# A change to a kernel

A Trainium2 kernel in Tile. Each change is traced through the code before it is run; then its result is given, and at the end why.

## The inputs

From the reference program:

~~~python
D_MODEL = 1024
BATCH = 1
SEQ = 1024
DEPTH = 1
PLE_DIM = 256
HEAD_DIM = 64
FOX_HEADS = 8
SB_HEADS = 8
FOX_WIDTH = FOX_HEADS * HEAD_DIM
SB_WIDTH = SB_HEADS * HEAD_DIM
D_FF = 2816
Q_BLOCK = 128
EPS = 1e-6
FORGET_BIAS_INIT = 2.0
IN_SIZES = (FOX_WIDTH, FOX_WIDTH, FOX_WIDTH, FOX_HEADS, SB_WIDTH, SB_WIDTH, SB_WIDTH, D_MODEL, D_MODEL)
IN_WIDTH = 3 * FOX_WIDTH + FOX_HEADS + 3 * SB_WIDTH + 2 * D_MODEL
kernel_name = "hybrid_fox_stickbreak_macaron_ple"
_drawn_inputs = setup_inputs
def setup_inputs(seed: int = 0) -> dict:
    key = jax.random.key(seed)
    ks = jax.random.split(key, 24)
    def w(k, shape, fan_in):
        return jax.random.normal(k, shape, jnp.float32) * (fan_in ** -0.5)
    def gain(k, shape):
        return 1.0 + 0.05 * jax.random.normal(k, shape, jnp.float32)
    L = DEPTH
    return {
        "x": jax.random.normal(ks[0], (BATCH, SEQ, D_MODEL), jnp.float32),
        "p": jax.random.normal(ks[1], (DEPTH, BATCH, SEQ, PLE_DIM), jnp.float32),
        "ffn1_norm": gain(ks[2], (L, D_MODEL)),
        "ffn1_w_gate": w(ks[3], (L, D_MODEL, D_FF), D_MODEL),
        "ffn1_w_up": w(ks[4], (L, D_MODEL, D_FF), D_MODEL),
        "ffn1_w_down": w(ks[5], (L, D_FF, D_MODEL), D_FF),
        "mix_norm": gain(ks[6], (L, D_MODEL)),
        "w_in": w(ks[7], (L, D_MODEL, IN_WIDTH), D_MODEL),
        "forget_bias": FORGET_BIAS_INIT + 0.1 * jax.random.normal(ks[8], (L, FOX_HEADS), jnp.float32),
        "q_norm": gain(ks[9], (L, HEAD_DIM)),
        "k_norm": gain(ks[10], (L, HEAD_DIM)),
        "w_branch_fox": w(ks[11], (L, FOX_WIDTH, D_MODEL), FOX_WIDTH),
        "w_branch_sb": w(ks[12], (L, SB_WIDTH, D_MODEL), SB_WIDTH),
        "w_out": w(ks[13], (L, D_MODEL, D_MODEL), D_MODEL),
        "ffn2_norm": gain(ks[14], (L, D_MODEL)),
        "ffn2_w_gate": w(ks[15], (L, D_MODEL, D_FF), D_MODEL),
        "ffn2_w_up": w(ks[16], (L, D_MODEL, D_FF), D_MODEL),
        "ffn2_w_down": w(ks[17], (L, D_FF, D_MODEL), D_FF),
        "ple_norm": gain(ks[18], (L, D_MODEL)),
        "w_ple_gate": w(ks[19], (L, D_MODEL, D_MODEL), D_MODEL),
        "w_ple_proj": w(ks[20], (L, PLE_DIM, D_MODEL), PLE_DIM),
    }
def setup_inputs(seed=0):
    import zlib
    import numpy as np
    out = dict(_drawn_inputs(seed))
    spreads = {}
    factors = {'ffn1_norm': 2.688,
     'forget_bias': 33.536,
     'q_norm': 7.221,
     'k_norm': 7.121,
     'ffn2_norm': 3.37,
     'ple_norm': 56.208}
    for name, (base, spread) in spreads.items():
        noise = np.random.default_rng([zlib.crc32(name.encode()), seed]).standard_normal(out[name].shape)
        drawn = base * np.exp(spread * noise) if base else spread * noise
        out[name] = __import__('jax').numpy.asarray(drawn.astype(out[name].dtype))
    for name, factor in factors.items():
        out[name] = (out[name] * factor).astype(out[name].dtype)
    return out
~~~

## The kernel

This version passes the check below. Parts that the changes do not touch are left out, as marked.

~~~python
from contextlib import ExitStack
from itertools import chain as seq, islice
import types
import concourse.bass as bass
import concourse.tile as tile
from concourse import mybir
from concourse._compat import with_exitstack
from concourse.masks import make_identity
F32 = mybir.dt.float32
F32R = mybir.dt.float32r
BF16 = mybir.dt.bfloat16
AF = mybir.ActivationFunctionType
# ... lines 13 to 15 left out
P = 128
S = 1024
D = 1024
FF = 2816
KD = D // P
NT = S // P
NF = FF // 256
HD = 64
NH = 8
EPS = 1e-6
# ... lines 26 to 37 left out
):
    nc = tc.nc
    cp = ctx.enter_context(tc.tile_pool(name="const", bufs=1))
    st = ctx.enter_context(tc.tile_pool(name="stats", bufs=4))
    sb = ctx.enter_context(tc.tile_pool(name="sb", bufs=2))
    pp = ctx.enter_context(tc.tile_pool(name="pp", bufs=2, space=bass.MemoryType.PSUM))
    dp = ctx.enter_context(tc.tile_pool(name="dram", bufs=1, space=bass.MemoryType.DRAM))
# ... lines 45 to 48 left out
    def slot(tag, shape, dt=F32):
        pad = -shape[-1] % 16
        t = sb.tile([*shape[:-1], shape[-1] + pad], dt, tag=tag, bufs=BUFS[tag], name=nm(tag))
        return t[:, :, :shape[-1]] if pad else t
    def stat(shape, tag, bufs=4):
        return st.tile(shape, F32, tag=tag, bufs=bufs, name=nm(tag))
    ring = [0, 0, 0]
    def bank(tag):
        return pp.tile([P, 512], F32, tag=tag, bufs=PSUM[tag], name=nm("ps"))
# ... lines 58 to 63 left out
    last = {}
    manual = [False]
    def pe(ins):
        order("pe", ins)
# ... lines 68 to 71 left out
        last[key] = ins
    def f(ap):
        return ap.bitcast(F32)
    def run(steps):
        for _ in steps:
            pass
    def weave(steps, side):
        done = 0
        for _ in steps:
# ... lines 81 to 84 left out
    def split(hi, lo, src, eng_hi, eng_lo, ordered=False):
# ... lines 86 to 92 left out
    def wraw_load(pieces, nk, n, tag="RAW"):
        raw = slot(tag, [P, nk, n])
        c = 0
        for src in pieces:
# ... lines 97 to 100 left out
    def wsplit(raw, nk, n, tags=("WH", "WL"), eng_lo=nc.gpsimd):
# ... lines 102 to 107 left out
    def wlow(raw, hi, nk, n, tag, eng_lo=nc.gpsimd):
# ... lines 109 to 130 left out
    ones1 = cp.tile([P, 1], F32, name="ones1")
    nc.vector.memset(ones1[:], 1.0)
    gains = cp.tile([P, 4, KD], F32, name="gains")
    for i, gain in enumerate((ffn1_norm, mix_norm, ffn2_norm, ple_norm)):
        nc.scalar.dma_start(gains[:, i, :], gain[0])
    xd = dp.tile([KD, P, S], F32, name="x_mid")
    pd = dp.tile([KD, P, S], F32, name="p_proj")
    yd = dp.tile([8, 2, P, S], F32, name="y_pairs")
# ... lines 139 to 192 stand in the diff
    def load_res(X, src, half, b):
        nc.sync.dma_start(X[half][:, 4 * b:4 * b + 4, :], src[4 * b:4 * b + 4, :, half * 512:half * 512 + 512].rearrange("k p n -> p k n"))
# ... lines 195 to 227 stand in the diff
            norm_sq(N[0], t)
# ... lines 229 to 276 stand in the diff
        eng.tensor_add(s12[:, 0, :], g1[:, 1, :], g2[:, 1, :])
        eng.tensor_sub(s12[:, 1, :], s12[:, 0, :], g1[:, 0, :])
        eng.tensor_sub(s34[:, 0, :], g1[:, 0, :], g1[:, 1, :])
        eng.tensor_sub(s34[:, 1, :], g2[:, 0, :], s12[:, 1, :])
# ... lines 281 to 283 left out
    def make_down(wdown, hid, chunks, scale, sum_tags):
        D_ = {}
        OP = {}
        A_ = {}
# ... lines 288 to 312 left out
        def load_hid(c, i, held=None):
            raw = A_[c, i] = []
# ... lines 315 to 330 left out
        def prep(c, i):
            wt = D_[c, *((0, 0), (1, 0), ("t2",), ("t1",), (1, 1), (0, 1), (1, 0))[i]]
            for which, src in ((1, wt), (0, A_.pop((c, i), ()))):
                k = 0
                for s in src:
                    k = operand(c, i, which, k, s)
            if c + 1 < len(chunks):
                if i == 3:
                    wd_block(c + 1, 0, 0, ("WH", "WH"))
                    wd_block(c + 1, 1, 0, (("RAW", "RAW"), ("WL", "WL"))[(c + 1) % 2])
                elif i == 5:
                    wd_block(c + 1, 0, 1, ("T", "T"))
                    wd_block(c + 1, 1, 1, ("T", "T"))
            if c and i < 2 or i in (3, 4):
                wd_sums(c, (1, 2, None, 3, 4)[i])
        def product(c, i, X):
            g = 0 if i in (0, 2, 5, 6) else 1
            fresh = i in (0, 1, 3)
            if fresh:
                groups[g] = [bank(t) for t in (("sc", "sc", "sc", "av"), ("pt", "pf", "pt", "pf"))[g]]
            act, wt = OP.pop((c, i))
            nk = chunks[c][1] - chunks[c][0]
            half, d = PR[i][2]
            def matmuls(t):
                n = 0
                for a, b in ((0, 0), (0, 1), (1, 0)):
                    for k in range(nk):
                        pe(nc.tensor.matmul(groups[g][t][:], wt[:, b, k, t * P:(t + 1) * P], act[:, a, k, :], start=(fresh and n == 0), stop=(i in (6, 1, 4) and n == 3 * nk - 1), skip_group_check=True))
                        n += 1
            def evict(t):
                xs = X[half][:, d * 4 + t, :]
                if scale == 1.0:
                    nc.vector.tensor_add(xs, groups[g][t][:], xs)
                else:
                    nc.vector.scalar_tensor_tensor(xs, groups[g][t][:], scale, xs, ALU.mult, ALU.add)
# ... lines 366 to 372 stand in the diff
        return seqn + [(n, 1), (n - 1, 4), (n, 2), (n, 6), (n, 5), (n, 7), (n - 1, 3), (n, 3), (n, 4)]
    def make_up(N, src, nm_, tags, first_fn, first_done=None, over=None):
        B = {}
        W, hls, E = {}, {}, {}
        turns = {"hl": 0}
        def load(n):
            W[n] = {"r": [slot(t, [P, 4, 256]) for t in tags["raw"].get(n, (("WH", "WH"), ("KH", "KL"))[n % 2])]}
            for kh in range(2):
                nc.sync.dma_start(W[n]["r"][kh][:], src(n)[:, 4 * kh:4 * kh + 4, :])
        def part(n, m):
            r = W[n]["r"]
            one, two = slice(0, P), slice(P, 256)
            if m in (6, 7):
                return W[n]["s"][:, 7 - m]
# ... lines 387 to 407 stand in the diff
            W[n]["s"] = slot(tags["sum"].get(n, "RAW"), [P, 2, 4, P])
            a11, a21, a22, s3, s2 = part(n, 1), part(n, 5), part(n, 4), part(n, 7), part(n, 6)
            eng.tensor_sub(s3, a11, a21)
            eng.tensor_add(a21, a21, a22)
            eng.tensor_sub(s2, a21, a11)
        def last_sum(n, eng=nc.gpsimd):
            eng.tensor_sub(part(n, 2), part(n, 2), part(n, 6))
        def prep(n, m, eng=nc.vector):
            if m == (2 if n == 3 else 1) and n > 2:
# ... lines 417 to 423 stand in the diff
                last_sum(n)
            if m == 3:
                if n + 2 < nm_:
                    load(n + 2)
# ... lines 428 to 510 stand in the diff
                for q in range(4):
                    combo_s(q, 7)
            elif s == 2:
                last_sum(1, nc.vector)
                last_sum(2, nc.vector)
            if 1 < s < 6:
# ... lines 517 to 523 stand in the diff
        LA = 4
        nm_ = 2 * NF
        seqn = up_order(nm_)
        U = make_up(N, lambda n: wsrc[n % 2][:, :, n // 2 * 256:n // 2 * 256 + 256], nm_, tags, AF.Silu)
        E = U.E
        def evict(n, m, ps):
            up, j = n % 2, n // 2
            if m == 1:
                E[n] = [slot(t, [P, 2, 512]) for t in (("GF", "RN"), ("Y", "Y"))[up]]
            e1, e2 = E[n]
# ... lines 534 to 567 left out
        with tc.manual_schedule():
            U.evict = evict
            entry(U)
            for s, (n, m) in enumerate(seqn):
# ... lines 572 to 575 left out
                if n % 2 and m == (4 if n == 1 else 3) and n < nm_ - 1:
                    hidden_sums(n, ("PT", "PT"))
                if s + LA < len(seqn):
                    if seqn[s + LA] == (nm_ - 2, 3):
                        down.wd_block(0, 0, 0, ("WH", "WH"))
                        down.load_hid(0, 0)
                if (n, m) == (nm_ - 1, 7):
                    down.wd_block(0, 1, 0, ("RAW", "RAW"))
                    down.load_hid(0, 1)
                    down.prep(0, 0)
                elif (n, m) == (nm_ - 1, 3):
# ... lines 587 to 593 stand in the diff
            load_resid(0)
            steps = [(c, i) for c in range(len(down.chunks)) for i in range(7)]
            for s, (c, i) in enumerate(steps):
                if s and s + 2 < len(steps):
                    down.load_hid(*steps[s + 2])
                if s != 1 and s + 1 < len(steps):
                    down.prep(*steps[s + 1])
                matmuls, evict_down = down.product(c, i, X)
# ... lines 602 to 613 left out
                final = c == len(down.chunks) - 1
# ... lines 615 to 623 left out
    def wload_nat(w, cols, tags=(("WH", "WL"), ("WH", "WL")), eng_lo=nc.gpsimd):
# ... lines 625 to 628 left out
    hT = []
# ... lines 630 to 663 left out
    def v_units(col, extra, cell, new_bank=fill_bank):
        n = 256 + extra
        add_load(cell, lambda: mix_nat([(col, col + n)], NAT))
        def unit(t):
# ... lines 668 to 673 left out
            src = ps[:, :256].rearrange("p (h d) -> p h d", h=4)
# ... lines 675 to 678 left out
    def fox_qk_units(pair, cell, tags=NAT, sq_tag="PT", new_bank=fill_bank):
        add_load(cell, lambda: mix_nat([(FQ + pair * P, FQ + pair * P + P), (FK + pair * P, FK + pair * P + P)], tags))
        def unit(t):
# ... lines 682 to 689 left out
            src = ps[:, :256].rearrange("p (s h d) -> p s h d", s=2, h=2)
# ... lines 691 to 703 left out
    def fill_stacks(stacks, ps, cs, gain=None):
        Q, KH, KL = stacks
# ... lines 706 to 712 left out
        for dst, src in ((Q[a, cs], KH[a, cs]), (Q[b, cs], KL[a, cs]), (KH[a, cs], KH[b, cs]), (KL[a, cs], KL[b, cs])):
# ... lines 714 to 751 left out
    def p_units(d, pT, new_bank):
        cell = {}
        add_load(cell, lambda: wload([kp(w_ple_proj[0])[:, :, d * 512:d * 512 + 512]], 2, 512))
        def fetch():
            weights(cell, 1)
            for k in range(2):
                pT[k] = slot("RAW", [P, S])
                nc.sync.dma_start(pT[k][:], p[0, 0, k * P:(k + 1) * P, :])
            return
            yield
# ... lines 762 to 785 left out
    def forget_logs(wk):
# ... lines 787 to 791 left out
        e, d, s, s2, acc = (wk[:, i, :] for i in range(5))
        nc.scalar.activation(e, y, AF.Abs)
        nc.scalar.activation(e, e, AF.Exp, scale=-1.0)
# ... lines 795 to 814 left out
        ps = [bank("sc"), bank("sc")]
# ... lines 816 to 828 left out
    def pop(upto=None):
        n = 1 + (len(pend) > 5)
        while pend and (n if upto is None else pend[0][:2] <= upto):
            pend.pop(0)[2]()
            n -= 1
# ... lines 834 to 837 left out
    def scores(step, fill):
        step["pr"] = []
        Q, KH, KL = step["st"]["st"]
        fox = step["fox"]
        def row(i):
# ... lines 843 to 845 left out
            T = slot("T", [P, S])
# ... lines 847 to 900 left out
    def apply(step, fill):
# ... lines 902 to 904 left out
        av = bank("av")
        pts = {}
        def transposes(kpair):
# ... lines 908 to 915 left out
            pt = slot("PT", [P, 2, 512], F32R)
            high = nc.scalar.copy(pt[:, 0, :width], ps[:, :width])
# ... lines 918 to 920 left out
            def low():
                ins = nc.vector.tensor_sub(pt[:, 1, :width], ps[:, :width], f(pt[:, 0, :width]))
                if not step["fox"]:
                    order("dve", ins)
            return low
        def values(kpair):
            pt = pts[kpair]
# ... lines 928 to 939 left out
        def turn_and_scan(kpair):
            low = transposes(kpair)
# ... lines 942 to 959 left out
        Y = step["y"]
# ... lines 961 to 963 left out
        def add():
# ... lines 965 to 981 left out
    def mix_start():
        mx["v"], mx["qk"] = {}, {}
        mx["u1"] = v_units(FV + 256, NH, mx["v"], wide_bank)
        tags = (("T", "Y"), ("T", "Y"))
        mx["u2"] = fox_qk_units(FOX_PAIRS[0], mx["qk"], tags, "KH", wide_bank)
        q0 = FOX_PAIRS[0] * P
        pieces = [[kp(win)[:, 4 * kh:4 * kh + 4, a:a + n] for a, n in cols] for cols in (((FV + 256, 256 + NH),), ((FQ + q0, P), (FK + q0, P))) for kh in range(2)]
        raws = {}
        N, Xs = [], []
        def gate_out(n, i, e):
            nc.sync.dma_start(gd[2 * n + i].rearrange("p (h n) -> p h n", h=2), e[:])
        def load_qk(i):
            if i == 0:
                raws["qk"] = [wraw_load(pieces[2 + kh], 4, 256, ("KH", "KL")[kh]) for kh in range(2)]
# ... lines 996 to 1003 stand in the diff
            if m == 1:
                E[n] = [slot(t, [P, 2, 512]) for t in ("GF", "RN")]
            e1, e2 = E[n]
            if m == 1:
                nc.scalar.copy(e1[:, 0, :], ps[:])
            elif m == 6:
                nc.scalar.copy(e1[:, 1, :], ps[:])
            elif m == 7:
                nc.scalar.copy(e2[:, 1, :], ps[:])
                nc.vector.tensor_add(e2[:, 1, :], e2[:, 1, :], F.bank_of[n, "d"][:])
                nc.scalar.activation(e2[:, 1, :], e2[:, 1, :], AF.Sigmoid)
            elif m == 2:
                nc.vector.tensor_add(e1[:, 0, :], e1[:, 0, :], ps[:])
            elif m == 3:
                nc.vector.tensor_add(e1[:, 1, :], e1[:, 1, :], ps[:])
                nc.scalar.activation(e1[:], e1[:], AF.Sigmoid)
                gate_out(n, 0, e1)
            elif m == 4:
                nc.scalar.activation(e2[:, 0, :], ps[:], AF.Sigmoid)
                gate_out(n, 1, e2)
        F.evict = evict
# ... lines 1025 to 1031 stand in the diff
            L = len(seqn)
            for s, (n, m) in enumerate(seqn):
                evict(n, m, F.product(n, m))
                F.begin(s)
                if s + 4 < L:
                    F.prep(*seqn[s + 4])
                if s == L - 16:
                    raws["v"] = [wraw_load(pieces[kh], 4, 256 + NH, "PT") for kh in range(2)]
                elif s == L - 5:
                    mx["v"]["w"] = [wsplit(raws["v"][kh], 4, 256 + NH, ("T", "WL")) for kh in range(2)]
                elif s == L - 2:
                    mx["qk"]["w"] = [wsplit(raws["qk"][kh], 4, 256, tags[kh]) for kh in range(2)]
# ... lines 1044 to 1050 stand in the diff
    def attention():
        fox_pairs = FOX_PAIRS
        vf1, vf0, vs0, vs1 = mx["v"], {}, {}, {}
        qk = [mx["qk"]] + [{} for _ in range(3)]
        stacks = [{} for _ in range(16)]
# ... lines 1056 to 1076 left out
        wk = slot("KL", [P, 6, NT * NH])
        sums = forget_logs(wk)
# ... lines 1079 to 1156 left out
        for half in range(2):
# ... lines 1158 to 1181 left out
    def fox_branch_units():
        cells = [{} for _ in range(5)]
        for m in range(5):
            add_load(cells[m], lambda m=m: wload([kp(w_branch_fox[0])[:, :, m * P:(m + 1) * P]], 4, P))
        def unit(m, half):
            if half == 0:
                A.append(slot(("Q", "KH", "KL", "Y", "GF")[m], [P, S]))
            a = A[m]
            ps = bank("pf")
# ... lines 1191 to 1197 stand in the diff
        def load_x(half):
            for k in range(KD):
# ... lines 1200 to 1251 stand in the diff
    nc.sync.dma_start(gqk[HD:P, :], k_norm[0].unsqueeze(1))
    nc.vector.tensor_scalar(gqk[0:HD, :], gqk[0:HD, :], HD ** -0.5, None, ALU.mult)
    attention()
    od = dp.tile([4, P, 7, 512], F32, name="branch_sums")
    xm = dp.tile([KD, P, S], F32, name="x_mix")
    xe = dp.tile([KD, P, S], F32, name="x_end")
    for m in range(5, KD):
        w = wload([kp(w_branch_fox[0])[:, :, m * P:(m + 1) * P]], 4, P)
        A.append(slot(("RN", "Q", "KH")[m - 5], [P, S]))
        for half in range(2):
            ps = bank(("sc", "sc", "sc", "pf", "pt", "pf")[2 * (m - 5) + half])
# ... lines 1263 to 1269 stand in the diff
        nc.sync.dma_start(gs[m][:], gd[KD + m].rearrange("p (h n) -> p h n", h=2))
        if KD + m in raw_gates:
            nc.scalar.activation(gs[m][:], gs[m][:], AF.Sigmoid)
    load_gate(0)
    w = wload([kp(w_branch_sb[0])[:, :, 0:P]], 4, P)
    for m in range(KD):
        nw = None
        if m + 1 < KD:
            load_gate(m + 1)
            nw = wload([kp(w_branch_sb[0])[:, :, (m + 1) * P:(m + 2) * P]], 4, P)
        if 1 < m < 6:
            load_res(Xm, xd, *((0, 0), (0, 1), (1, 1), (1, 0))[m - 2])
        if m == 4:
            oproj.wd_block(0, 0, 0, ("Y", "Y"))
        elif m == 6:
            oproj.prep(0, 0)
        elif m == 7:
            oproj.wd_block(0, 1, 0, ("RAW", "RAW"))
        g = gs[m]
        for half in range(2):
# ... lines 1290 to 1299 left out
    N = []
    def second_entry(F):
# ... lines 1302 to 1308 left out
        for i in range(7):
            if 0 < i < 5:
                oproj.load_hid(0, i + 2)
            if 1 < i < 6:
                oproj.prep(0, i + 1)
            matmuls, evict = oproj.product(0, i, Xm)
            if i == 0:
                for t in range(4):
                    matmuls(t)
                oproj.wd_sums(0, 1)
                oproj.wd_sums(0, 2)
                oproj.prep(0, 2)
# ... lines 1321 to 1327 stand in the diff
                up_step(N, Xm, xm, F, i, t)
        up_first(N, F)
# ... lines 1330 to 1356 stand in the diff
            if m == 1:
                nc.scalar.copy(e1[:, 0, :], ps[:])
            elif m == 6:
                nc.scalar.copy(e1[:, 1, :], ps[:])
            elif m == 7:
                nc.scalar.copy(e2[:, 1, :], ps[:])
# ... lines 1363 to 1403 stand in the diff
        "forget_bias", "q_norm", "k_norm", "w_branch_fox", "w_branch_sb", "w_out", "ffn2_norm",
        "ffn2_w_gate", "ffn2_w_up", "ffn2_w_down", "ple_norm", "w_ple_gate", "w_ple_proj"]
_OUTS = [((1, 1024, 1024), "float32")]
def kernel(**inputs):
# ... lines 1408 to 1414 left out
    for name in _INS:
# ... lines 1416 to 1418 left out
        elif name in ("ffn1_norm", "mix_norm", "ffn2_norm", "ple_norm"):
# ... lines 1420 to 1422 left out
        args.append(nc.dram_tensor(f"in_{name}_dram", a.shape, _mybir.dt.from_np(a.dtype), kind="ExternalInput").ap())
    for i, (shape, dtype) in enumerate(_OUTS):
        dt = _mybir.dt.from_np(_np.dtype(dtype))
        args.append(nc.dram_tensor(f"out_{i}_dram", shape, dt, kind="ExternalOutput").ap())
# ... lines 1427 to 1431 left out
~~~

## The check

Each version is built for the chip and then run in the instruction-level simulator with its race detector on. The run must end, and the outputs must be finite and agree with the reference within bounds. A version can fail by a data race, a semaphore race, a deadlock, NaN or inf, wrong values, a read of memory that it has not written, or a refusal by the build. The simulator fills memory that was never written with NaN and refuses most reads of bytes that still belong to an earlier tile. Tile gives a tile its slot at its first write; tiles of one tag take their slots in the order in which the code first writes them, while other ready work may be reordered; a deadlock over slots is found when the kernel is built.

## Change 1, to the kernel above

~~~diff
--- before.py
+++ after.py
@@ -139,54 +139,54 @@
     gd = dp.tile([16, P, S], F32, name="gates")
     fd = dp.tile([NH, S], F32, name="forget_sums")
     ad = [dp.tile([NF, P, 7, 512], F32, name=f"hidden_{i}") for i in range(2)]
-    def norm_begin(X, i, tags):
-        return {"x": X, "g": gains[:, i, :], "tags": tags, "s": {}}
-    def norm_at(N, k):
-        if "w" in N:
-            i, j = k % 4, k // 4
-            if i not in N["w"]:
-                N["w"][i] = slot(N["tags"][i], [P, 2, 512])
-            return N["w"][i][:, j, :]
-        i, j = divmod(k, 2)
-        if i not in N["s"]:
-            N["s"][i] = slot(N["tags"][i], [P, 2, 512])
-        return N["s"][i][:, j, :]
-    def norm_sq(N, k, eng=nc.gpsimd):
-        d = norm_at(N, k)
+    def scratch():
+        return {"t": [slot("PT", [P, 2, 512]) for _ in range(2)], "n": 0}
+    def norm_begin(X, i, half, q, tags=("Q", "Q", "KH", "KH")):
+        return {"x": X, "g": gains[:, i, :], "half": half, "q": q, "tags": tags, "w": {}}
+    def norm_sq(N, k, eng=nc.gpsimd, ps=None):
+        q = N["q"]
+        if ps is None and "acc" not in N:
+            d = N["acc"] = q["t"][0][:, N["half"], :]
+            nc.scalar.activation(d, N["x"][:, k, :], AF.Square, scale=D ** -0.5)
+            return
+        q["n"] += 1
+        d = q["t"][1][:, q["n"] % 2, :]
         nc.scalar.activation(d, N["x"][:, k, :], AF.Square, scale=D ** -0.5)
-        if "acc" in N:
+        if ps is None:
             eng.tensor_add(N["acc"], N["acc"], d)
-        else:
-            N["acc"] = d
+            return
+        for t in range(4):
+            pe(nc.tensor.matmul(ps[:, t:t + 1], d[:, t * P:(t + 1) * P], ones1[:], start=(k == 0 and t == 0), stop=(k == KD - 1), skip_group_check=True))
     def norm_sum(N, ps):
         acc = N.pop("acc")
         for t in range(4):
             pe(nc.tensor.matmul(ps[:, t:t + 1], acc[:, t * P:(t + 1) * P], ones1[:], start=True, stop=True))
+        norm_pow(N, ps)
+    def norm_pow(N, ps):
         rs = N["r"] = stat([P, 4], "rs")
-        nc.vector.tensor_scalar(rs[:], ps[:, 0:4], EPS, None, ALU.add)
+        nc.scalar.activation(rs[:], ps[:, 0:4], AF.Copy, bias=EPS)
         nc.gpsimd.tensor_tensor(rs[:], rs[:], mhalf[:, 0:4], ALU.pow)
     def norm_row(N, ps):
         rs = N.pop("r")
         for t in range(4):
             pe(nc.tensor.transpose(ps[:, t * P:(t + 1) * P], rs[:, t:t + 1].broadcast_to([P, P]), identf[:]))
         N["row"] = ps
+    def norm_at(N, k):
+        if N["half"] == 0:
+            return N["x"][:, k, :]
+        i, j = k % 4, k // 4
+        if i not in N["w"]:
+            N["w"][i] = slot(N["tags"][i], [P, 2, 512])
+        return N["w"][i][:, j, :]
     def norm_mul(N, k):
         nc.vector.scalar_tensor_tensor(norm_at(N, k), N["x"][:, k, :], N["g"][:, k:k + 1], N["row"][:], ALU.mult, ALU.mult)
     def norm_high(N, k):
         if "B" not in N:
             N["B"] = [slot("H", [P, 2, 4, 512], F32R) for _ in range(2)]
-        nc.scalar.copy(N["B"][k // 4][:, 0, k % 4, :], norm_at(N, k))
+        nc.scalar.copy(N["B"][k // 4][:, 0, k % 4, :], N["x"][:, k, :])
     def norm_low(N, k, eng=nc.vector):
         B = N["B"][k // 4]
-        eng.tensor_sub(B[:, 1, k % 4, :], norm_at(N, k), f(B[:, 0, k % 4, :]))
-    zero = []
-    def busy(src=None):
-        if src is None:
-            zero.append(slot("T", [P, P]))
-            nc.vector.memset(zero[0][:], 0.0)
-            zero.append(bank("av"))
-            return
-        pe(nc.tensor.matmul(zero[1][:], zero[0][:], src, start=True, stop=True))
+        eng.tensor_sub(B[:, 1, k % 4, :], N["x"][:, k, :], f(B[:, 0, k % 4, :]))
     def finished(X, dst, half, k):
         if k % 2:
             nc.sync.dma_start(dst[k - 1:k + 1, :, half * 512:half * 512 + 512].rearrange("k p n -> p k n"), X[half][:, k - 1:k + 1, :])
@@ -195,33 +195,34 @@
     def products(F):
         ps = F.product(1, 1)
         F.evict(1, 1, ps)
-        F.sums(1, nc.vector)
-        F.b(3)
         ps = F.product(1, 2)
-        F.prep(1, 5)
+        F.t(0)
+        F.t(1)
+        F.l(0)
+        F.evict(1, 2, ps)
         F.prep(2, 1)
-        F.evict(1, 2, ps)
-        for k in range(4):
-            F.t(k)
-            if k:
-                F.l(k - 1)
-                F.u(k - 1, nc.gpsimd)
+        F.t(2)
+        F.l(1)
+        F.t(3)
+        F.l(2)
         F.l(3)
-        F.u(3, nc.gpsimd)
+        F.prep(2, 2)
         F.plain(0, 1)
         for k in range(4):
-            F.v(k)
-            F.s(k, 6)
-        F.prep(2, 2)
+            F.u(k)
+            if k:
+                F.s(k - 1, 6)
         F.plain(1, 1)
+        F.s(3, 6)
         F.prep(1, 6)
-    def up_begin(N, X, gi, F, i, tags):
+    def up_begin(N, X, gi, F, i):
         if not N:
-            N.append(norm_begin(X[0], gi, tags[0]))
-            N.append(norm_begin(X[1], gi, tags[1]))
-            N[1]["w"] = {}
-        if i == 6:
+            q = scratch()
+            N.extend(norm_begin(X[half], gi, half, q) for half in range(2))
+        if i == 4:
             F.load(0)
+        elif i == 5:
+            F.load(1)
     def up_step(N, X, dst, F, i, t):
         if i == 1:
             finished(X, dst, 0, t)
@@ -229,48 +230,56 @@
         elif i == 4:
             finished(X, dst, 0, 4 + t)
             norm_sq(N[0], 4 + t, nc.vector if t == 3 else nc.gpsimd)
+            if t == 3:
+                F.prep(0, 1)
+                F.prep(0, 2)
         elif i == 5:
             if t == 0:
                 norm_sum(N[0], bank("pt"))
-            elif t == 1:
+            elif t == 2:
                 norm_row(N[0], bank("pf"))
-            for k in ((), (0, 1), (2, 3, 4), (5, 6, 7))[t]:
+            for k in ((), (), (0, 1, 2, 3), (4, 5, 6))[t]:
                 norm_mul(N[0], k)
             finished(X, dst, 1, 4 + t)
             norm_sq(N[1], 4 + t)
         elif i == 6:
             finished(X, dst, 1, t)
-            if t == 2:
-                F.prep(0, 1)
-            for k in ((0, 1), (2, 3, 4), (5, 6), (7,))[t]:
+            if t == 0:
+                norm_mul(N[0], 7)
+            for k in ((0, 1, 2), (3, 4), (5, 6), (7,))[t]:
                 norm_high(N[0], k)
             norm_sq(N[1], t, nc.vector if t == 3 else nc.gpsimd)
-            for k in ((0, 1), (2, 3, 4), (5, 6), (7,))[t]:
-                norm_low(N[0], k, nc.gpsimd if k in (4, 5) else nc.vector)
+            for k in ((0, 1, 2), (3, 4), (5, 6), (7,))[t]:
+                norm_low(N[0], k)
     def up_first(N, F):
-        F.load(1)
-        F.prep(0, 2)
+        F.load(2)
         F.plain(0, 0, (0,))
         norm_sum(N[1], bank("sc"))
         F.prep(0, 5)
-        F.prep(0, 4, nc.gpsimd)
+        F.prep(0, 4)
+        F.prep(1, 1)
+        F.prep(1, 2)
+        F.sums(1, nc.vector)
         F.plain(0, 0, (1,))
         norm_row(N[1], bank("av"))
+        F.prep(1, 5)
+        F.plain(1, 0)
+        combos(F)
+        products(F)
+    def combos(F):
         F.a(0)
-        F.plain(1, 0, (0,))
+        F.b(0, nc.gpsimd)
         F.a(1)
-        F.b(0)
-        F.prep(1, 1)
-        F.load(2)
-        F.plain(1, 0, (1,))
+        F.b(1, nc.gpsimd)
         F.a(2)
-        F.b(1)
-        F.prep(1, 2)
+        F.b(2, nc.gpsimd)
         F.a(3)
-        F.b(2)
-        products(F)
-    HOMES = {"12": "X", 3: ("T",) * 4, 5: "H", 6: "H", 7: "X", 4: "X"}
-    UP_TAGS = {"raw": {0: ("RAW", "RAW"), 1: ("WH", "WH"), 2: ("RAW", "RAW"), 3: ("WH", "WH"), 4: ("KH", "KL")}, "sum": {1: "WH", 2: "KL", 3: "KL"}, "w": ("Q", "Q", "KH", "KH"), "hl": ("WL", "WL", "WL", "KL") + ("PT",) * 4 + ("WL", "WL", "WL", "PT"), "B": HOMES}
+        for k in range(3):
+            F.b(k)
+        F.b(3, nc.vector)
+        F.b(3)
+    HOMES = {"12": ("T",) * 4, 3: "H", 5: "X", 6: "H", 7: ("T",) * 4, 4: "X"}
+    UP_TAGS = {"raw": {0: ("GF", "RN"), 1: ("WH", "WH"), 2: ("RAW", "RAW"), 3: ("WH", "WH"), 4: ("KH", "KL")}, "sum": {1: "WH", 2: "KL", 3: "KL"}, "hl": ("WL", "WL", "WL", "KL") + ("PT",) * 4 + ("WL", "WL", "WL", "PT"), "B": HOMES}
     PR = ((0, 0, (0, 0)), (1, 1, (0, 0)), (4, 2, (0, 1)), (3, 3, (1, 1)), (6, 4, (0, 1)), (5, 5, (1, 1)), (2, 6, (1, 0)))
     def block_sums(out, g1, g2, tags, eng=nc.gpsimd):
         s12, s34 = (slot(t, [P, 2, 512]) for t in tags)
@@ -366,7 +375,7 @@
             return matmuls, evict
         return types.SimpleNamespace(wd_block=wd_block, wd_sums=wd_sums, load_hid=load_hid, operand=operand, prep=prep, product=product, chunks=chunks)
     def up_order(nm_):
-        seqn = [(1, 5), (2, 1), (1, 6), (2, 2), (1, 7), (2, 6), (2, 5), (1, 3), (2, 7), (1, 4)]
+        seqn = [(2, 1), (1, 5), (2, 2), (1, 6), (1, 7), (2, 6), (2, 5), (1, 3), (2, 7), (1, 4)]
         for n in range(3, nm_ - 1):
             seqn += [(n, 1), (n - 1, 4), (n, 2), (n - 1, 3), (n, 6), (n, 5), (n, 7)]
         n = nm_ - 1
@@ -387,21 +396,21 @@
             return {1: r[0][:, :, one], 5: r[0][:, :, two], 2: r[1][:, :, one], 3: r[1][:, :, one], 4: r[1][:, :, two]}[m]
         def plain(f_, half, parts=(0, 1), out=True):
             if parts[0] == 0:
-                bank_of["plain"] = bank(("pt", "pf")[f_])
-            ps = bank_of["plain"]
+                bank_of["plain", f_] = bank(("pt", "pf")[f_])
+            ps = bank_of["plain", f_]
             i = 12 * parts[0]
             for kh in parts:
-                hl, rb = hls[0, ((1, 2), (5, 4))[f_][kh]], B[("12", 3)[kh]] if half else N[0]["B"][kh]
+                hl, rb = hls[0, ((1, 2), (5, 4))[f_][kh]], B[("12", 3)[kh]] if half else whole(N[0]["B"][kh])
                 for a, b in ((0, 0), (1, 0), (0, 1)):
                     for k in range(4):
-                        pe(nc.tensor.matmul(ps[:], hl[:, a, k, :], right(rb, b, k), start=(i == 0), stop=(i == 23)))
+                        pe(nc.tensor.matmul(ps[:], hl[:, a, k, :], rb[b](k), start=(i == 0), stop=(i == 23)))
                         i += 1
             if i == 24 and out:
                 silu(f_, half)
         def silu(f_, half):
             if 0 not in E:
                 E[0] = [slot(t, [P, 2, 512]) for t in ("GF", "RN")]
-            nc.scalar.activation(E[0][f_][:, half, :], bank_of.pop("plain")[:], first_fn)
+            nc.scalar.activation(E[0][f_][:, half, :], bank_of.pop(("plain", f_))[:], first_fn)
             if first_done is not None and half:
                 first_done(0, f_, E[0][f_])
         def sums(n, eng=nc.gpsimd):
@@ -417,7 +426,7 @@
                 sums(n, nc.vector if n == 3 else nc.gpsimd)
             k = turns["hl"]
             turns["hl"] += 1
-            tag = tags["hl"][k] if k < len(tags["hl"]) else ("WL", "WL", "WL", "Q", "Q", "PT")[k % 6]
+            tag = tags["hl"][k] if k < len(tags["hl"]) else tags.get("cycle", ("WL", "WL", "WL", "Q", "Q", "PT"))[k % 6]
             hl = hls[n, m] = slot(tag, [P, 2, 4, P], F32R)
             split(hl[:, 0], hl[:, 1], part(n, m), nc.scalar, eng)
             if m == 2 and n > 2:
@@ -428,83 +437,77 @@
                 elif over is not None:
                     over(n + 2 - nm_)
         bank_of = {}
-        def product(n, m):
+        def product(n, m, cols=slice(0, 512)):
             key = (n, {1: "b", 6: "b", 7: "b", 4: "b", 2: "a", 5: "d", 3: "d"}[m])
             if m in (1, 2, 5):
                 bank_of[key] = bank({"b": "sc", "a": "pt", "d": "pf"}[key[1]])
             ps = bank_of[key]
             first, final = m in (1, 2, 5), m in (4, 2, 3)
-            hl = hls.pop((n, m))
+            hl = hls[n, m]
+            if cols.stop == 512:
+                del hls[n, m]
             i = 0
             for a, b in ((0, 0), (0, 1), (1, 0)):
                 for k in range(4):
-                    pe(nc.tensor.matmul(ps[:], hl[:, a, k, :], rhs(m, b, k), start=(first and i == 0), stop=(final and i == 11), skip_group_check=True))
+                    pe(nc.tensor.matmul(ps[:, cols], hl[:, a, k, :], B[m][b](k)[:, cols], start=(first and i == 0), stop=(final and i == 11), skip_group_check=True))
                     i += 1
             return ps
-        def rhs(m, b, k):
-            return right(B[m], b, k)
+        def whole(t):
+            return lambda k: t[:, 0, k, :], lambda k: t[:, 1, k, :]
         def home(m):
             tag = tags["B"][m]
             if isinstance(tag, str):
-                return slot(tag, [P, 2, 4, 512], F32R)
-            return [slot(t, [P, 2, 512], F32R) for t in tag]
-        def right(t, b, k):
-            if isinstance(t, list):
-                return t[2 * b + k // 2][:, k % 2, :]
-            return t[:, b, k, :]
+                return whole(slot(tag, [P, 2, 4, 512], F32R))
+            t = [slot(x_, [P, 2, 512], F32R) for x_ in tag]
+            return lambda k: t[k // 2][:, k % 2, :], lambda k: t[2 + k // 2][:, k % 2, :]
+        def xk(half, k):
+            return norm_at(N[half], k)
         def high(m, k, src):
-            nc.scalar.copy(right(B[m], 0, k), src)
+            nc.scalar.copy(B[m][0](k), src)
         def low(m, k, src, eng=nc.vector):
-            eng.tensor_sub(right(B[m], 1, k), src, f(right(B[m], 0, k)))
-        t1s = {}
-        def t1(k):
-            if "t1" in tags:
-                if not t1s:
-                    t1s[0] = slot(tags["t1"], [P, 4, 512])
-                return t1s[0][:, k, :]
-            if k // 2 not in t1s:
-                t1s[k // 2] = slot(("RN", "GF")[k // 2], [P, 2, 512])
-            return t1s[k // 2][:, k % 2, :]
-        def wk(k, i):
-            return N[1]["w"][k][:, i, :]
+            eng.tensor_sub(B[m][1](k), src, f(B[m][0](k)))
         def combo_a(k):
             if k == 0:
-                B[1], B[2] = N[0]["B"]
+                B[1], B[2] = (whole(t) for t in N[0]["B"])
                 B[3] = home(3)
                 B["12"] = home("12")
             norm_mul(N[1], k)
             norm_mul(N[1], k + 4)
-            high("12", k, wk(k, 0))
-            high(3, k, wk(k, 1))
-        def combo_b(k):
-            low("12", k, wk(k, 0))
-            low(3, k, wk(k, 1), nc.gpsimd)
+            high("12", k, xk(1, k))
+            high(3, k, xk(1, k + 4))
+        def combo_b(k, eng=None):
+            if eng is not None:
+                low("12", k, xk(1, k), eng)
+            else:
+                low(3, k, xk(1, k + 4))
         def combo_t(k):
             if k == 0:
                 B[5] = home(5)
-            d = t1(k)
-            nc.vector.tensor_sub(d, wk(k, 0), f(right(B[1], 0, k)))
-            nc.vector.tensor_sub(d, d, f(right(B[1], 1, k)))
-            high(5, k, d)
+            nc.vector.tensor_sub(xk(0, k), xk(1, k), xk(0, k))
+            high(5, k, xk(0, k))
         def combo_l(k):
-            low(5, k, t1(k))
-        def combo_u(k, eng=nc.vector):
-            eng.tensor_sub(wk(k, 0), wk(k, 1), wk(k, 0))
-        def combo_v(k):
-            nc.vector.tensor_sub(wk(k, 1), wk(k, 1), t1(k))
+            low(5, k, xk(0, k))
+        def combo_u(k):
+            nc.vector.tensor_sub(xk(1, k), xk(1, k + 4), xk(1, k))
+            nc.vector.tensor_sub(xk(1, k + 4), xk(1, k + 4), xk(0, k))
+            if k == 0:
+                B[6] = home(6)
+            high(6, k, xk(1, k + 4))
         def combo_s(k, m):
+            if m == 6:
+                low(6, k, xk(1, k + 4))
+                return
             if k == 0:
-                B[m] = home(m)
-            high(m, k, wk(k, 7 - m))
-            low(m, k, wk(k, 7 - m))
+                B[7] = home(7)
+            high(7, k, xk(1, k))
+            low(7, k, xk(1, k))
         def combo_d(k):
-            nc.vector.tensor_sub(wk(k, 0), f(right(B[2], 0, k)), wk(k, 1))
-            nc.vector.tensor_add(wk(k, 0), wk(k, 0), f(right(B[2], 1, k)))
+            nc.vector.tensor_sub(xk(1, k), xk(0, k + 4), xk(1, k + 4))
         def combo_e(k):
             if k == 0:
                 B[4] = home(4)
-            high(4, k, wk(k, 0))
-            low(4, k, wk(k, 0))
+            high(4, k, xk(1, k))
+            low(4, k, xk(1, k))
         def begin(s):
             if s == 0:
                 sums(2, nc.vector)
@@ -517,7 +520,7 @@
                 combo_d(s - 2)
             if 2 < s < 7:
                 combo_e(s - 3)
-        return types.SimpleNamespace(a=combo_a, b=combo_b, t=combo_t, l=combo_l, u=combo_u, v=combo_v, s=combo_s, load=load, prep=prep, sums=sums, last_sum=last_sum, plain=plain, silu=silu, product=product, begin=begin, E=E, B=B, bank_of=bank_of)
+        return types.SimpleNamespace(a=combo_a, b=combo_b, t=combo_t, l=combo_l, u=combo_u, s=combo_s, load=load, prep=prep, sums=sums, last_sum=last_sum, plain=plain, silu=silu, product=product, begin=begin, E=E, B=B, bank_of=bank_of)
     def ffn(N, wg, wu, wd, resid, hid, tags, entry, tail):
         wsrc = [kp(w[0]) for w in (wg, wu)]
         wdown = wd[0].rearrange("(j k p) n -> k p j n", k=2, p=P)
@@ -587,7 +590,7 @@
                     down.wd_block(0, 0, 1, ("T", "T"))
                     down.wd_block(0, 1, 1, ("T", "T"))
             down.load_hid(0, 2)
-            X = [slot("X", [P, KD, 512]) for _ in range(2)]
+            X = [slot("X", [P, KD, 512]) for _ in range(2)][::-1]
             def load_resid(half):
                 for b in range(2):
                     load_res(X, resid, half, b)
@@ -996,8 +999,8 @@
         cycle = ("WL", "WL", "WL", "Q", "Q", "PT")
         hl = ["WL", "WL", "WL", "KL"] + ["PT"] * 4 + ["WL", "WL", "WL", "PT"]
         hl += [cycle[k % 6] for k in range(12, 7 * NG - 6)] + ["WL", "WH", "WH", "Q"]
-        tags_g = {"raw": UP_TAGS["raw"], "sum": UP_TAGS["sum"], "w": UP_TAGS["w"], "hl": hl, "t1": "X",
-                  "B": {"12": "H", 3: "H", 5: ("Y", "Y", "T", "T"), 6: ("T",) * 4, 7: "X", 4: "X"}}
+        tags_g = {"raw": UP_TAGS["raw"], "sum": UP_TAGS["sum"], "hl": hl,
+                  "B": {"12": "H", 3: "H", 5: "X", 6: ("T",) * 4, 7: ("T", "T", "Y", "Y"), 4: "X"}}
         F = make_up(N, lambda n: kp(win)[:, :, GFOX + n * 256:GFOX + n * 256 + 256], NG, tags_g, AF.Sigmoid, gate_out, load_qk)
         E = F.E
         def evict(n, m, ps):
@@ -1025,7 +1028,7 @@
         def begin(i, X):
             if not Xs:
                 Xs.extend(X)
-            up_begin(N, X, 1, F, i, (("WL", "WL", "WL", "WH"), UP_TAGS["w"]))
+            up_begin(N, X, 1, F, i)
         def end():
             up_first(N, F)
             seqn = up_order(NG)
@@ -1044,7 +1047,7 @@
             for cell in loads[:2]:
                 cell[1] = None
             B0, B1 = N[0]["B"], (F.B["12"], F.B[3])
-            hT.extend([lambda a, k: B0[k // 4][:, a, k % 4, :], lambda a, k: B1[k // 4][:, a, k % 4, :]])
+            hT.extend([lambda a, k: B0[k // 4][:, a, k % 4, :], lambda a, k: B1[k // 4][a](k % 4)])
             for _, g in mx["u1"]:
                 run(g)
         return types.SimpleNamespace(begin=begin, step=lambda i, t: up_step(N, Xs, xd, F, i, t), end=end)
@@ -1191,7 +1194,7 @@
             yield from branch_steps(ps, 0, m, half, weights(cells[m]))
             gated(a[:, half * 512:half * 512 + 512], ps, 0, m, half)
         return [(12 * 0.216, unit(m, half)) for m in range(5) for half in range(2)]
-    X = [slot("X", [P, KD, 512]) for _ in range(2)]
+    X = [slot("X", [P, KD, 512]) for _ in range(2)][::-1]
     N = []
     xs = x[0].rearrange("(k p) n -> k p n", p=P)
     def first_entry(F):
@@ -1200,52 +1203,60 @@
                 nc.sync.dma_start(X[half][:, k, :], xs[k, :, half * 512:half * 512 + 512])
         load_x(0)
         nc.scalar.activation(stat([P, 1], "ss")[:], mhalf[:, 0:1], AF.Silu)
-        busy()
         F.load(0)
         load_x(1)
         F.load(1)
-        N.append(norm_begin(X[0], 0, ("PT", "WL", "WL", "PT")))
-        N.append(norm_begin(X[1], 0, ("Q", "Q", "KH", "KL")))
-        N[1]["w"] = {}
+        q = scratch()
+        N.append(norm_begin(X[0], 0, 0, scratch()))
+        N.append(norm_begin(X[1], 0, 1, q, ("Q", "Q", "KH", "KL")))
+        ps = bank("sc")
         for k in range(KD):
-            norm_sq(N[0], k, nc.vector)
-            busy(X[0][:, k, :])
-        norm_sum(N[0], bank("pt"))
-        norm_row(N[0], bank("pf"))
+            norm_sq(N[0], k, ps=ps)
+        norm_pow(N[0], ps)
+        norm_row(N[0], bank("av"))
+        F.prep(0, 1)
         for k in range(4):
             norm_mul(N[0], k)
             norm_high(N[0], k)
-        F.prep(0, 1)
-        for k in range(4):
-            norm_low(N[0], k)
-        for k in range(4, 8):
-            norm_mul(N[0], k)
-            norm_high(N[0], k)
+        F.prep(0, 5)
+        norm_mul(N[0], 4)
+        norm_high(N[0], 4)
+        norm_low(N[0], 0)
+        norm_mul(N[0], 5)
+        norm_high(N[0], 5)
+        norm_low(N[0], 1)
+        norm_sq(N[1], 0)
+        norm_sq(N[1], 1)
+        norm_mul(N[0], 6)
+        norm_high(N[0], 6)
+        norm_low(N[0], 2)
+        norm_mul(N[0], 7)
+        norm_high(N[0], 7)
+        norm_low(N[0], 3)
         F.prep(0, 2)
-        for k in range(4, 8):
-            norm_low(N[0], k, nc.gpsimd if k in (5, 7) else nc.vector)
-        F.prep(0, 5)
-        F.plain(0, 0, (0,))
+        norm_sq(N[1], 2)
+        norm_low(N[0], 4)
+        norm_low(N[0], 5)
+        norm_sq(N[1], 3)
         F.prep(0, 4)
-        for k in range(KD):
-            norm_sq(N[1], k, nc.vector if k > 5 else nc.gpsimd)
+        norm_low(N[0], 6)
+        norm_low(N[0], 7)
+        for k in range(4, KD):
+            norm_sq(N[1], k)
+        F.plain(0, 0, (0,), False)
+        F.plain(1, 0, (0,), False)
         F.plain(0, 0, (1,))
-        F.plain(1, 0, (0,))
         norm_sum(N[1], bank("sc"))
         F.prep(1, 1)
+        F.prep(1, 2)
+        F.sums(1, nc.vector)
         F.plain(1, 0, (1,))
         norm_row(N[1], bank("av"))
-        F.a(0)
-        F.a(1)
-        F.b(0)
-        F.prep(1, 2)
+        F.prep(1, 5)
         F.load(2)
-        F.a(2)
-        F.b(1)
-        F.a(3)
-        F.b(2)
+        combos(F)
         products(F)
-    tags = {"raw": {1: ("KH", "KL")}, "sum": {}, "w": ("Q", "Q", "KH", "KL"), "hl": ("WL", "WL", "WL", "WH") + ("PT",) * 4 + ("WL", "WL", "WL", "PT"), "B": HOMES}
+    tags = {"raw": {1: ("KH", "KL")}, "sum": {}, "hl": ("WL", "WL", "WL", "WH") + ("PT",) * 4 + ("WL", "WL", "WL", "PT"), "B": HOMES}
     ffn(N, ffn1_w_gate, ffn1_w_up, ffn1_w_down, xs, ad[0], tags, first_entry, mix_start())
     gqk = cp.tile([P, 1], F32, name="gqk")
     nc.sync.dma_start(gqk[0:HD, :], q_norm[0].unsqueeze(1))
@@ -1263,7 +1274,7 @@
             run(branch_steps(ps, 0, m, half, w))
             gated(A[m][:, half * 512:half * 512 + 512], ps, 0, m, half)
     oproj = make_down(w_out[0].rearrange("(j k p) n -> k p j n", k=2, p=P), od, [(0, 4)], 1.0, ("WH", "PT"))
-    Xm = [slot("X", [P, KD, 512]) for _ in range(2)]
+    Xm = [slot("X", [P, KD, 512]) for _ in range(2)][::-1]
     gs = {}
     def load_gate(m):
         gs[m] = slot(("T", "T", "T", "T", "KL", "Q", "T", "T")[m], [P, 2, 512])
@@ -1321,7 +1332,7 @@
                 for t in range(4):
                     evict(t)
                 continue
-            up_begin(N, Xm, 2, F, i, (("WL", "Y", "WL", "WL"), UP_TAGS["w"]))
+            up_begin(N, Xm, 2, F, i)
             for t in range(4):
                 matmuls(t)
                 evict(t)
@@ -1330,27 +1341,36 @@
     def ple_start():
         N, Xs, T = [], [], {}
         todo = [(0, 0), (0, 1), (1, 1), (1, 0), (2, 1), (3, 0), (3, 1), (2, 0)]
-        tags_p = {"raw": UP_TAGS["raw"], "sum": UP_TAGS["sum"], "w": UP_TAGS["w"], "hl": UP_TAGS["hl"], "t1": "X",
-                  "B": {"12": "H", 3: "H", 5: ("T",) * 4, 6: "X", 7: "X", 4: "H"}}
+        tags_p = {"raw": UP_TAGS["raw"], "sum": UP_TAGS["sum"], "hl": UP_TAGS["hl"], "cycle": ("WL", "WL", "WL", "PT", "PT", "PT"),
+                  "B": {"12": "H", 3: "H", 5: "X", 6: ("T",) * 4, 7: "H", 4: "X"}}
+        lag = []
         def fetch():
             if todo:
                 n, i = todo.pop(0)
-                r = T[n, i] = [slot(t, [P, 2, 512]) for t in (("KH", "KH") if (n, i) == (2, 0) else ("T", "Y"))]
+                tag = "KH" if (n, i) == (2, 0) else ("Y", "T")[len(T) % 2]
+                r = T[n, i] = [slot(tag, [P, 2, 512]) for _ in range(2)]
                 for t, src in zip(r, (pd, xe)):
                     nc.sync.dma_start(t[:], src[2 * n + i].rearrange("p (h n) -> p h n", h=2))
-        def finish(n, i, e, hs=slice(0, 2), eng=nc.gpsimd, more=True):
-            pt, xt = T[n, i]
-            eng.tensor_mul(e[:, hs], e[:, hs], pt[:, hs])
-            eng.tensor_add(e[:, hs], e[:, hs], xt[:, hs])
-            nc.sync.dma_start(out[0, (2 * n + i) * P:(2 * n + i + 1) * P, :].rearrange("p (h n) -> p h n", h=2)[:, hs], e[:, hs])
-            if more:
-                fetch()
-                if (n, i) == (2, 1):
+        def finish(n, i, e, h=slice(0, 2), cols=slice(0, 512), more=True):
+            def work():
+                pt, xt = T[n, i]
+                nc.vector.tensor_mul(e[:, h, cols], e[:, h, cols], pt[:, h, cols])
+                nc.vector.tensor_add(e[:, h, cols], e[:, h, cols], xt[:, h, cols])
+                nc.sync.dma_start(out[0, (2 * n + i) * P:(2 * n + i + 1) * P, :].rearrange("p (h n) -> p h n", h=2)[:, h, cols], e[:, h, cols])
+                if more:
                     fetch()
+                    if (n, i) == (2, 1):
+                        fetch()
+            lag.append(work)
+        def catch_up():
+            while lag:
+                lag.pop(0)()
         F = make_up(N, lambda n: kp(w_ple_gate[0])[:, :, n * 256:n * 256 + 256], 4, tags_p, AF.Sigmoid, finish)
         E = F.E
         h0, h1 = slice(0, 1), slice(1, 2)
         def evict(n, m, ps):
+            done = lag[:]
+            lag.clear()
             if m == 1:
                 E[n] = [slot(t, [P, 2, 512]) for t in ("GF", "RN")]
             e1, e2 = E[n]
@@ -1363,41 +1383,46 @@
                 nc.vector.tensor_add(e2[:, 1, :], e2[:, 1, :], F.bank_of[n, "d"][:])
                 nc.scalar.activation(e2[:, 1, :], e2[:, 1, :], AF.Sigmoid)
                 if n == 3:
-                    finish(n, 1, e2, h1, nc.vector, False)
+                    finish(n, 1, e2, h1, more=False)
             elif m == 2:
                 nc.vector.tensor_add(e1[:, 0, :], e1[:, 0, :], ps[:])
                 if n == 3:
                     nc.scalar.activation(e1[:, 0, :], e1[:, 0, :], AF.Sigmoid)
-                    finish(n, 0, e1, h0, nc.vector, False)
+                    finish(n, 0, e1, h0, more=False)
             elif m == 3:
                 nc.vector.tensor_add(e1[:, 1, :], e1[:, 1, :], ps[:])
-                if n == 3:
-                    nc.scalar.activation(e1[:, 1, :], e1[:, 1, :], AF.Sigmoid)
-                    finish(n, 0, e1, h1, nc.vector, False)
-                else:
-                    nc.scalar.activation(e1[:], e1[:], AF.Sigmoid)
-                    finish(n, 0, e1)
-            elif m == 4:
+                hs = h1 if n == 3 else slice(0, 2)
+                nc.scalar.activation(e1[:, hs], e1[:, hs], AF.Sigmoid)
+                finish(n, 0, e1, hs, more=n < 3)
+            elif m == 4 and n < 3:
                 nc.scalar.activation(e2[:, 0, :], ps[:], AF.Sigmoid)
-                if n == 3:
-                    finish(n, 1, e2, h0, nc.vector, False)
-                else:
-                    finish(n, 1, e2)
+                finish(n, 1, e2)
+            for work in done:
+                work()
         F.evict = evict
+        def last(ps, cols):
+            e2 = E[3][1]
+            nc.scalar.activation(e2[:, 0, cols], ps[:, cols], AF.Sigmoid)
+            finish(3, 1, e2, h0, cols, False)
         def begin(i, X):
             if not Xs:
                 Xs.extend(X)
-            up_begin(N, X, 3, F, i, (("WL", "WL", "WL", "WH"), UP_TAGS["w"]))
+            up_begin(N, X, 3, F, i)
         def end():
             fetch()
             fetch()
             up_first(N, F)
             seqn = up_order(4)
-            for s, (n, m) in enumerate(seqn):
+            for s, (n, m) in enumerate(seqn[:-1]):
                 evict(n, m, F.product(n, m))
                 F.begin(s)
                 if s + 4 < len(seqn):
                     F.prep(*seqn[s + 4])
+            for cols in (slice(0, 256), slice(256, 512)):
+                ps = F.product(3, 4, cols)
+                catch_up()
+                last(ps, cols)
+            catch_up()
         return types.SimpleNamespace(begin=begin, step=lambda i, t: up_step(N, Xs, xe, F, i, t), end=end)
     ffn(N, ffn2_w_gate, ffn2_w_up, ffn2_w_down, xm, ad[1], UP_TAGS, second_entry, ple_start())
 _INS = ["x", "p", "ffn1_norm", "ffn1_w_gate", "ffn1_w_up", "ffn1_w_down", "mix_norm", "w_in",
~~~

### Trace

1. Inventory, in diff order.
   - `norm_begin`/`norm_at`: half 0 is now normalised in place in its X tile. `scratch()` adds two PT tiles. `norm_pow` moves the EPS add to ScalarE.
   - `busy` goes.
   - `products`, `up_begin`, `up_step`, `up_first` and the new `combos` reorder work. Loads and preps of n=0 come earlier (i=4, 5).
   - `HOMES`: "12" and 7 on T×4, 3 and 6 on H, 5 and 4 on X. Raw 0 goes to GF/RN.
   - `up_order` starts with (2,1).
   - `plain` keys its bank by f_. `product` takes `cols`. B entries become pairs of lambdas.
   - The combos use `xk` in place of `wk` and `t1`.
   - The X lists are reversed. `tags_g` and `tags_p` get new homes. `hT` indexes lambdas.
   - `first_entry` sums squares in PSUM. `ple_start` delays `finish` by one evict and splits the last product.

2. Does the PSUM sum of squares accumulate rightly? `start=(k == 0 and t == 0)` fires once. By the Trainium skill's PSUM page, that first matmul clears the bits of the whole bank, so columns 1 to 3 overwrite at k=0 and add for k=1..7. Nothing else is started in that bank before `norm_pow` reads it. The sums are right.

3. Is `nc.scalar.activation(rs[:], ps[:, 0:4], AF.Copy, bias=EPS)` legal? ScalarE reads PSUM and adds an immediate bias. The `pow` stays on GpSimd with SBUF operands only. Legal.

4. Does in-place normalising lose x? `finished(X, dst, 0, ...)` stores half 0 at i=1 and i=4, and `norm_mul(N[0], k)` first runs at i=5, t=2. Tile orders the DMA read before the overwrite. The residual is reloaded by `load_resid` or `load_res`, or read from `xe`. No loss.

5. Arithmetic of the combos.
   - Per k, t: X0[k] = w0 − X0[k]. u: w0 = w1 − w0, then w1 = w1 − X0[k].
   - Operand 6 comes from w1, operand 7 from w0, and d gives w0 = X0[k+4] − w1.
   - The old forms used `t1` for X0[k] and B[2] high plus low for X0[k+4]. The values are the same.
   - `low(5, k, xk(0, k))` runs before anything overwrites xk(0,k). All `norm_low(N[0], ...)` precede `combo_t`.

6. Lambda pairs. `whole(t)` and `home(m)` both return two callables. `plain` calls `rb[b](k)`, with `whole(N[0]["B"][kh])` for half 0. `product` calls `B[m][b](k)`. `hT` uses `B1[k // 4][a](k % 4)`. Every use matches.

7. Preps against products. The preps run (0,1),(0,2),(0,5),(0,4),(1,1),(1,2),(1,5),(2,1),(2,2),(1,6); `first_entry` only swaps the order within n=0. The loop starts (2,1),(1,5),(2,2),(1,6), all prepared. (1,7) is prepared at s=0, four ahead. `prep(1,5)` follows `sums(1)`, which forms a21+a22, and `prep(1,1)` reads the unchanged a11. `last_sum(1)` at s=2 precedes `prep` of (1,3), index 7, made at s=3. Consistent.

8. Split last product. At cols 0:256 `hls[3,4]` stays, since stop is 256; at 256:512 it is deleted. ScalarE reads the first half of the bank while the second is to be written: Tile serialises two engines on one bank within a tensor. No conflict there.

9. Delayed `finish`. E[0] of the PLE gate waits in `lag` until `evict(2, 1)`, which first writes E[2] from GF by `nc.scalar.copy`, then runs the VectorE work on E[0]. If GF had two slots, ScalarE would wait for that VectorE work and its store. The work comes next on VectorE and needs nothing later from ScalarE. No cycle.

10. X slots. Tiles on X: X[0], X[1], then home 5, then home 4. The BUFS line is left out. With the former `HOMES` the code never needs more than two at once: "12" takes X[0]'s slot, 7 takes X[1]'s, and 4 takes the slot of "12" after `plain(1, 1)`. A tile is 8×512×4 = 16 KiB, so a spare third is unlikely but not excluded.
    - Home 5 is first written at `combo_t(0)`. X[1] was last read by `norm_mul(N[1], 7)` in `combo_a(3)`. Its slot is free.
    - Home 5 stays live until the last (n,5). So home 4 must take X[0]'s slot.

11. When is X[0] free? Its last reader is `combo_d(3)`: `xk(0, k + 4)` is `N[0]["x"][:, 7, :]`. `begin` runs `combo_d(s - 2)` for s=2..5 and `combo_e(s - 3)` for s=3..6.
    - s=2: d(0).
    - s=3: d(1), then e(0): `B[4] = home(4)`, `high(4, 0, ...)` on ScalarE, `low(4, 0, ...)` on VectorE.
    - s=4: d(2), e(1). s=5: d(3), e(2).
    
    The first write of home 4 is therefore two trips before d(2) and d(3) have read X[0].

12. Does that close into a cycle? `high(4, 0)` waits for X[0]'s release, which waits for d(3) on VectorE. `low(4, 0)` on VectorE reads what `high(4, 0)` wrote and stands before d(2) and d(3) in the code. VectorE is strict FIFO by the Trainium skill's PSUM page. If issue follows code order, VectorE stops at `low(4, 0)`, d(3) never runs and the slot is never released. Formerly d read B[2] and `w`, and with the former `HOMES` 4 took the slot of "12", so no such tie existed.

13. Could reordering open it? d(2) and d(3) depend only on `combo_s(q, 7)` and earlier work, so a scheduler free to move ready work may issue them before `low(4, 0)`. But the loop stands under `with tc.manual_schedule():`, whose name points to code order. What it keeps is not printed. Reversing `X` does not help: slots go by first write, and X[0]'s last reader is unchanged.

14. Remaining places. PT for `scratch()` and the earlier WL, WH and GF/RN loads during the down phase depend on BUFS and on `operand` tags left out; nothing printed shows a clash. The T and Y homes reuse tiles freed by `plain(1, 1)`.

15. Weighing. Values, bits and operand rules close. The one serious point is home 4 asking for X[0]'s slot at s=3 while X[0] is read until s=5, with `low(4, 0)` ahead of that read on the same in-order engine. With two X slots and code order it is a slot deadlock found at the build, in the first FFN already. A third slot or reordering would let the version pass. The forecast is deadlock, with real doubt.

Verdict before the run: it deadlocks (chance of passing: 42 in 100).

### Result

The version deadlocked.

~~~text
DeadlockException: Deadlock detected!
Tile KL_70_567 (needed by I-569, InstDMACopy from kernel.py::390) is waiting for a slot of tag 'KL' of pool 'sb' (bufs=2); all of that tag's slots are held by KL_42_344, KL_7_128.
Tile X_67_560 (needed by I-561, InstTensorCopy from kernel.py::466) is waiting for a slot of tag 'X' of pool 'sb' (bufs=2); all of that tag's slots are held by X_2_102, X_47_383.
If the tiles on a line above must be live at the same time, raise bufs= for their tag or give some of them another tag.
  line 1452, in kernel: with _tile.TileContext(nc) as tc:
~~~

## Trying a fix

Steps 10 to 12 found this: `X_67_560` is home 4, `X_2_102` `X[0]` and `X_47_383` home 5. The `KL` line follows from the stall. Every `combo_d` must precede `combo_e(0)`; mending `begin` serves all users and leaves the `Q` releases where they were.

~~~diff
--- before.py
+++ after.py
@@ -517,6 +517,7 @@
                 last_sum(1, nc.vector)
                 last_sum(2, nc.vector)
-            if 1 < s < 6:
-                combo_d(s - 2)
+            if 1 < s < 4:
+                combo_d(2 * s - 4)
+                combo_d(2 * s - 3)
             if 2 < s < 7:
                 combo_e(s - 3)
~~~

At s=2 and s=3 all four `combo_d` calls now stand before the first write of home 4, so `X[0]` is released by work already queued. Operand 7 is split at s=0, so its source may be overwritten. `KL_70_567` can then take a slot after `prep(1, 4)`. The remaining doubt is a slot clash in the later phases, whose early loads into `GF`, `RN`, `WL` and `PT` meet counts not printed. Chance of passing: 72 in 100.

The patched version passed the check.

The run confirms that the build no longer deadlocks and that the patched version passes; it was not run on a chip. The patch cures the fault for the check. It gives up the interleaving of d(2) and d(3) with e(0) to e(2), now that all four `combo_d` calls come first. No other place needs mending, since every user goes through `begin`. The doubt over later phases rested on counts not printed.

## Why change 1 failed

The deciding rule starts from the check's own: a tile gets its slot at its first write; with both slots of a tag held, that write waits for the last read or write of a holder, here the read of `X[0]` in d(3). A reader held behind work that needs that write, as d(2) and d(3) are behind `low(4, 0)` on VectorE, cannot free it. Before the change, `combo_d` read `B[2]` and the `w` tiles, so no X tile was kept for d(3).

On a chip. The build stops while the instructions are being ordered, so no program exists and nothing reaches a chip.

The trace in hindsight. The forecast was right. Steps 11 and 12 decided it. The message settles the doubts of steps 10 and 13: `bufs=2`, and the later reads did not pass the waiting write. Both had rested on the left-out BUFS and on a guess from the name `manual_schedule`.

Step 11's "two trips before d(2) and d(3)" is true of d(3) only; d(2) comes one trip after e(0). Step 1's "preps of n=0 come earlier (i=4, 5)" is wrong for i=5, where only `F.load(1)` was added; at i=4 n=0 is loaded and (0, 1) and (0, 2) are prepared, while (0, 5) and (0, 4) stay in `up_first`. Step 14's "T and Y homes reuse tiles freed by `plain(1, 1)`" holds only for T in `HOMES`; in `tags_g` and `tags_p` "12" and 3 are on H. The trace left the KL wait unseen.

To carry over. When a rewrite moves a tile's last read later, check that this read does not have to wait for work that itself waits for the tile's slot, whether through a dependency or by standing behind that work on one engine.
